# Placement of the sub-key table loads in the step plan of a two-layer HGRN2 / MLA / PEER diffusion step

A Trainium2 kernel in raw Bass, reviewed for correctness before it was run.

## The reference

~~~python
import jax
import jax.numpy as jnp
from jax import lax
import numpy as np
D_MODEL = 1024
BATCH = 1
SEQ = 128
DEPTH = 2
DEC_BATCH = 1
DEC_SEQ = 512
PAST_LEN = 128
GRID_W = 64
EPS = 1e-6
HG_HEADS = 8
HG_DK = 64
HG_DV = 64
HG_CHUNK = 32
FORGET_FLOOR = 1e-6
MLA_HEADS = 8
MLA_Q_LORA = 384
MLA_KV_LORA = 256
MLA_NOPE = 64
MLA_ROPE = 32
MLA_V = 64
MLA_SCALE = (MLA_NOPE + MLA_ROPE) ** -0.5
ROPE_AXIS_DIM = MLA_ROPE // 2
ROPE_BASE = 10000.0
Q_BLOCK = 128
MIX_WIDTH = HG_HEADS * HG_DV + MLA_HEADS * MLA_V
IN_WIDTHS = (HG_HEADS * HG_DK, HG_HEADS * HG_DK, HG_HEADS * HG_DK, HG_HEADS * HG_DV, HG_HEADS * HG_DV, MLA_Q_LORA, MLA_KV_LORA, MLA_ROPE)
IN_WIDTH = 3 * HG_HEADS * HG_DK + 2 * HG_HEADS * HG_DV + MLA_Q_LORA + MLA_KV_LORA + MLA_ROPE
PEER_HEADS = 8
PEER_NKEYS = 128
PEER_EXPERTS = PEER_NKEYS * PEER_NKEYS
PEER_DQ = 256
PEER_TOPK = 16
TOK_BLOCK = 128
kernel_name = 'hymba_hgrn2_mla_peer_diffusion_step'
def rmsnorm(x, g):
    xf = x.astype(jnp.float32)
    y = xf * lax.rsqrt(jnp.mean(xf * xf, axis=-1, keepdims=True) + EPS)
    return (y * g.astype(jnp.float32)).astype(x.dtype)
def hgrn_lower_bounds(logits):
    p = jax.nn.softmax(logits.astype(jnp.float32), axis=1)
    return jnp.cumsum(p, axis=1) - p[:, :1]
def log_forget(z, lb):
    B, L, _ = z.shape
    zf = z.astype(jnp.float32).reshape(B, L, HG_HEADS, HG_DK)
    lb = lb.reshape(HG_HEADS, HG_DK)
    f = lb + (1.0 - lb) * jax.nn.sigmoid(zf)
    return jnp.log(jnp.maximum(f, FORGET_FLOOR))
def chunk_gla(q, logf, v, S0):
    B, L, H, dk = q.shape
    dv = v.shape[-1]
    n_chunks = L // HG_CHUNK
    k = -jnp.expm1(logf)
    def to_chunks(t):
        return jnp.moveaxis(t.astype(jnp.float32).reshape(B, n_chunks, HG_CHUNK, H, t.shape[-1]), 1, 0)
    mask = jnp.tril(jnp.ones((HG_CHUNK, HG_CHUNK), dtype=bool))[None, :, :, None, None]
    def step(S, inp):
        qc, gc, kc, vc = inp
        b = jnp.cumsum(gc, axis=1)
        o_inter = jnp.einsum('bthk,bhkv->bthv', qc * jnp.exp(b), S)
        diff = b[:, :, None] - b[:, None, :]
        decay = jnp.where(mask, jnp.exp(jnp.where(mask, diff, 0.0)), 0.0)
        A = jnp.einsum('bthk,btshk,bshk->bhts', qc, decay, kc)
        o_intra = jnp.einsum('bhts,bshv->bthv', A, vc)
        b_end = b[:, -1]
        S_new = jnp.exp(b_end)[..., None] * S + jnp.einsum('bshk,bshv->bhkv', kc * jnp.exp(b_end[:, None] - b), vc)
        return S_new, o_inter + o_intra
    S_final, o = lax.scan(step, S0.astype(jnp.float32), (to_chunks(q), to_chunks(logf), to_chunks(k), to_chunks(v)))
    return jnp.moveaxis(o, 0, 1).reshape(B, L, H, dv), S_final
def axial_rope_tables(L):
    rows = L // GRID_W
    row = jnp.broadcast_to(jnp.arange(rows)[:, None], (rows, GRID_W)).reshape(L).astype(jnp.float32)
    col = jnp.broadcast_to(jnp.arange(GRID_W)[None, :], (rows, GRID_W)).reshape(L).astype(jnp.float32)
    inv = 1.0 / (ROPE_BASE ** (jnp.arange(0, ROPE_AXIS_DIM, 2, dtype=jnp.float32) / ROPE_AXIS_DIM))
    ang = jnp.concatenate([row[:, None] * inv, col[:, None] * inv], axis=-1)
    return jnp.cos(ang), jnp.sin(ang)
def apply_axial_rope(x, cos, sin):
    half = ROPE_AXIS_DIM // 2
    xr = x.astype(jnp.float32).reshape(x.shape[:-1] + (2, 2, half))
    x1, x2 = xr[..., 0, :], xr[..., 1, :]
    c = cos.reshape(cos.shape[:-1] + (2, half))
    s = sin.reshape(sin.shape[:-1] + (2, half))
    out = jnp.stack([x1 * c - x2 * s, x1 * s + x2 * c], axis=-2)
    return out.reshape(x.shape).astype(x.dtype)
def attend(q_nope, q_pe, k_nope, k_pe, v):
    B, Lq, H, _ = q_nope.shape
    nb = Lq // Q_BLOCK
    def to_blocks(t):
        return jnp.moveaxis(t.reshape(B, nb, Q_BLOCK, H, t.shape[-1]), 1, 0)
    def block(args):
        qn, qp = args
        s = jnp.einsum('bqhd,bkhd->bhqk', qn, k_nope) + jnp.einsum('bqhr,bkr->bhqk', qp, k_pe)
        p = jax.nn.softmax(s.astype(jnp.float32) * MLA_SCALE, axis=-1)
        return jnp.einsum('bhqk,bkhd->bqhd', p.astype(v.dtype), v)
    o = lax.map(block, (to_blocks(q_nope), to_blocks(q_pe)))
    return jnp.moveaxis(o, 0, 1).reshape(B, Lq, H * v.shape[-1])
def mla_kv_up(ckv, w_kvb):
    B, L, _ = ckv.shape
    kv = (ckv @ w_kvb).reshape(B, L, MLA_HEADS, MLA_NOPE + MLA_V)
    return kv[..., :MLA_NOPE], kv[..., MLA_NOPE:]
def peer(h, w_q, sub_keys, u, v):
    B, L, D = h.shape
    tokens = h.reshape(B * L // TOK_BLOCK, TOK_BLOCK, D)
    k1 = sub_keys[0].astype(jnp.float32)
    k2 = sub_keys[1].astype(jnp.float32)
    def block(xb):
        q = (xb @ w_q).astype(jnp.float32).reshape(TOK_BLOCK, PEER_HEADS, 2, PEER_DQ // 2)
        s1 = jnp.einsum('thd,hkd->thk', q[:, :, 0], k1)
        s2 = jnp.einsum('thd,hkd->thk', q[:, :, 1], k2)
        v1, i1 = lax.top_k(s1, PEER_TOPK)
        v2, i2 = lax.top_k(s2, PEER_TOPK)
        cand_s = (v1[..., :, None] + v2[..., None, :]).reshape(TOK_BLOCK, PEER_HEADS, PEER_TOPK * PEER_TOPK)
        cand_i = (i1[..., :, None] * PEER_NKEYS + i2[..., None, :]).reshape(TOK_BLOCK, PEER_HEADS, PEER_TOPK * PEER_TOPK)
        best_s, best_pos = lax.top_k(cand_s, PEER_TOPK)
        idx = jnp.take_along_axis(cand_i, best_pos, axis=-1)
        gate = jax.nn.softmax(best_s, axis=-1)
        ue = u[idx]
        act = jax.nn.gelu(jnp.einsum('td,thkd->thk', xb, ue).astype(jnp.float32), approximate=False)
        ve = v[idx]
        return jnp.einsum('thk,thkd->td', (gate * act).astype(xb.dtype), ve)
    out = lax.map(block, tokens)
    return out.reshape(B, L, D)
def trunk_layer(x, cond, l, P, lb, ctx):
    B, L, _ = x.shape
    mod = jax.nn.silu(cond) @ P['w_ada'][l] + P['b_ada'][l]
    mod = mod[None, None] if cond.ndim == 1 else mod[:, None]
    shift1, scale1, gate1, shift2, scale2, gate2 = jnp.split(mod, 6, axis=-1)
    h = rmsnorm(x, P['norm_mix'][l]) * (1 + scale1) + shift1
    proj = h @ P['w_in'][l]
    split_points = [int(s) for s in np.cumsum(np.array(IN_WIDTHS))[:-1]]
    hq, hff, hfb, hi, hgt, cq, ckv_raw, kpe = jnp.split(proj, split_points, axis=-1)
    q = hq.reshape(B, L, HG_HEADS, HG_DK) * (HG_DK ** -0.5)
    logf_f = log_forget(hff, lb[0, l])
    logf_b = log_forget(hfb, lb[1, l])
    v_in = hi.reshape(B, L, HG_HEADS, HG_DV)
    if ctx is None:
        S0_f = jnp.zeros((B, HG_HEADS, HG_DK, HG_DV), jnp.float32)
        S0_b = S0_f
    else:
        S0_f = ctx[2][:, 0]
        S0_b = ctx[2][:, 1]
    o_f, S_f = chunk_gla(q, logf_f, v_in, S0_f)
    o_b, S_b = chunk_gla(q[:, ::-1], logf_b[:, ::-1], v_in[:, ::-1], S0_b)
    o = rmsnorm(o_f + o_b[:, ::-1], P['hgrn_norm'][l]) * jax.nn.silu(hgt.reshape(B, L, HG_HEADS, HG_DV).astype(jnp.float32))
    hg_out = o.reshape(B, L, HG_HEADS * HG_DV).astype(x.dtype)
    cq = rmsnorm(cq, P['mla_q_norm'][l])
    qf = (cq @ P['mla_wqb'][l]).reshape(B, L, MLA_HEADS, MLA_NOPE + MLA_ROPE)
    q_nope, q_pe = qf[..., :MLA_NOPE], qf[..., MLA_NOPE:]
    ckv = rmsnorm(ckv_raw, P['mla_kv_norm'][l])
    k_nope, v_att = mla_kv_up(ckv, P['mla_wkvb'][l])
    if ctx is None:
        attn = attend(q_nope, q_pe, k_nope, kpe, v_att)
        new_ctx = (ckv, kpe, jnp.stack([S_f, S_b], axis=1))
    else:
        cos, sin = axial_rope_tables(L)
        q_pe = apply_axial_rope(q_pe, cos[:, None], sin[:, None])
        kpe_lat = apply_axial_rope(kpe, cos, sin)
        kn_c, v_c = mla_kv_up(ctx[0], P['mla_wkvb'][l])
        attn = attend(q_nope, q_pe,
                      jnp.concatenate([kn_c.astype(k_nope.dtype), k_nope], axis=1),
                      jnp.concatenate([ctx[1].astype(kpe_lat.dtype), kpe_lat], axis=1),
                      jnp.concatenate([v_c.astype(v_att.dtype), v_att], axis=1))
        new_ctx = None
    mix = jnp.concatenate([hg_out, attn.astype(x.dtype)], axis=-1) @ P['w_out'][l]
    x = x + gate1 * mix
    h2 = rmsnorm(x, P['norm_ffn'][l]) * (1 + scale2) + shift2
    x = x + gate2 * peer(h2, P['peer_wq'][l], P['peer_keys'][l], P['peer_u'][l], P['peer_v'][l])
    return x, new_ctx
def setup_inputs(seed: int = 0) -> dict:
    key = jax.random.key(seed)
    ks = jax.random.split(key, 24)
    nrm = jax.random.normal
    D = D_MODEL
    f32 = jnp.float32
    return {
        'x_prompt': nrm(ks[0], (BATCH, SEQ, D), f32),
        'x_sample': nrm(ks[1], (DEC_BATCH, DEC_SEQ, D), f32),
        'cache_ckv': nrm(ks[2], (DEC_BATCH, DEPTH, PAST_LEN, MLA_KV_LORA), f32),
        'cache_kpe': nrm(ks[3], (DEC_BATCH, DEPTH, PAST_LEN, MLA_ROPE), f32),
        'state_hgrn': 0.5 * nrm(ks[4], (DEC_BATCH, DEPTH, 2, HG_HEADS, HG_DK, HG_DV), f32),
        'c': nrm(ks[5], (DEC_BATCH, D), f32),
        'c_ctx': nrm(ks[6], (D,), f32),
        'w_ada': 0.5 * D ** -0.5 * nrm(ks[7], (DEPTH, D, 6 * D), f32),
        'b_ada': 0.01 * nrm(ks[8], (DEPTH, 6 * D), f32),
        'norm_mix': 1.0 + 0.02 * nrm(ks[9], (DEPTH, D), f32),
        'w_in': D ** -0.5 * nrm(ks[10], (DEPTH, D, IN_WIDTH), f32),
        'hgrn_lb_logits': 0.5 * nrm(ks[11], (2, DEPTH, HG_HEADS * HG_DK), f32),
        'hgrn_norm': 1.0 + 0.02 * nrm(ks[12], (DEPTH, HG_DV), f32),
        'mla_q_norm': 1.0 + 0.02 * nrm(ks[13], (DEPTH, MLA_Q_LORA), f32),
        'mla_wqb': MLA_Q_LORA ** -0.5 * nrm(ks[14], (DEPTH, MLA_Q_LORA, MLA_HEADS * (MLA_NOPE + MLA_ROPE)), f32),
        'mla_kv_norm': 1.0 + 0.02 * nrm(ks[15], (DEPTH, MLA_KV_LORA), f32),
        'mla_wkvb': MLA_KV_LORA ** -0.5 * nrm(ks[16], (DEPTH, MLA_KV_LORA, MLA_HEADS * (MLA_NOPE + MLA_V)), f32),
        'w_out': MIX_WIDTH ** -0.5 * nrm(ks[17], (DEPTH, MIX_WIDTH, D), f32),
        'norm_ffn': 1.0 + 0.02 * nrm(ks[18], (DEPTH, D), f32),
        'peer_wq': D ** -0.5 * nrm(ks[19], (DEPTH, D, PEER_HEADS * PEER_DQ), f32),
        'peer_keys': (PEER_DQ // 2) ** -0.5 * nrm(ks[20], (DEPTH, 2, PEER_HEADS, PEER_NKEYS, PEER_DQ // 2), f32),
        'peer_u': D ** -0.5 * nrm(ks[21], (DEPTH, PEER_EXPERTS, D), f32),
        'peer_v': 0.5 * nrm(ks[22], (DEPTH, PEER_EXPERTS, D), f32),
        'final_norm': 1.0 + 0.02 * nrm(ks[23], (D,), f32),
    }
def reference(x_prompt, x_sample, cache_ckv, cache_kpe, state_hgrn, c, c_ctx,
              w_ada, b_ada, norm_mix, w_in, hgrn_lb_logits, hgrn_norm,
              mla_q_norm, mla_wqb, mla_kv_norm, mla_wkvb, w_out, norm_ffn,
              peer_wq, peer_keys, peer_u, peer_v, final_norm):
    P = {
        'w_ada': w_ada, 'b_ada': b_ada, 'norm_mix': norm_mix, 'w_in': w_in,
        'hgrn_norm': hgrn_norm, 'mla_q_norm': mla_q_norm, 'mla_wqb': mla_wqb,
        'mla_kv_norm': mla_kv_norm, 'mla_wkvb': mla_wkvb, 'w_out': w_out,
        'norm_ffn': norm_ffn, 'peer_wq': peer_wq, 'peer_keys': peer_keys,
        'peer_u': peer_u, 'peer_v': peer_v,
    }
    lb = hgrn_lower_bounds(hgrn_lb_logits)
    xp = x_prompt
    ckvs, kpes, states = [], [], []
    for l in range(DEPTH):
        xp, (ckv_l, kpe_l, st_l) = trunk_layer(xp, c_ctx, l, P, lb, None)
        ckvs.append(ckv_l)
        kpes.append(kpe_l)
        states.append(st_l)
    xs = x_sample
    for l in range(DEPTH):
        xs, _ = trunk_layer(xs, c, l, P, lb, (cache_ckv[:, l], cache_kpe[:, l], state_hgrn[:, l]))
    y_prompt = rmsnorm(xp, final_norm)
    y_sample = rmsnorm(xs, final_norm)
    new_cache_ckv = jnp.stack(ckvs, axis=1)
    new_cache_kpe = jnp.stack(kpes, axis=1)
    new_state_hgrn = jnp.stack(states, axis=1).astype(x_prompt.dtype)
    return (y_prompt, y_sample, new_cache_ckv, new_cache_kpe, new_state_hgrn)
_drawn_inputs = setup_inputs
def setup_inputs(seed=0):
    import zlib
    import numpy as np
    out = dict(_drawn_inputs(seed))
    spreads = {}
    factors = {'cache_ckv': 3.699,
     'cache_kpe': 5.31,
     'state_hgrn': 5.131,
     'b_ada': 2.905,
     'norm_mix': 2.785,
     'hgrn_norm': 6.389,
     'mla_q_norm': 8.0,
     'mla_kv_norm': 2.831,
     'norm_ffn': 9.106,
     'final_norm': 8.222}
    for name, (base, spread) in spreads.items():
        noise = np.random.default_rng([zlib.crc32(name.encode()), seed]).standard_normal(out[name].shape)
        drawn = base * np.exp(spread * noise) if base else spread * noise
        out[name] = jnp.asarray(drawn.astype(out[name].dtype))
    for name, factor in factors.items():
        out[name] = (out[name] * factor).astype(out[name].dtype)
    return out
~~~

## The kernel before

This version failed with a data race:

~~~text
RaceCondition: Single-core race (core 0)
WRITE(wkvb) without proper synchronization with prior op WRITE(wkvb) that updates s_keys to 48, but this WRITE only waited on s_keys >= 32. Both are SDMA packets (numbered per (queue, engine) ring, over the whole run, in the order their producers registered them): prior is packets on HWDGE queue of SP (qSPDynamicHW) engines 0,1,2,3,4,5,6,7,8,9,10,11,12,13,14,15 (#302 on engine 0); current is packets on HWDGE queue of SP (qSPDynamicHW) engines 0,1,2,3,4,5,6,7,8,9,10,11,12,13,14,15 (#303 on engine 0): same ring (engine 0), but no packet from #302 up to (not including) #303 carries DMB or WB, and [cut]
Prior Instruction I-637 :  SP DMACopy wait:S[s_it]>=431 out=[dt.float32@wkvb_set:[[2048, 128], [1, 2048]]] in=[dt.float32@in_keys_set+262144:[[2048, 128], [1, 2048]]] queue=qSPDynamicHW mode=Copy oob_is_err=True cce_op=AluOpType.bypass single_packet=False ant_dge_precooked=True  update:S[s_keys]+=16
Current Instruction I-639 :  SP DMACopy wait:S[s_it]>=440 out=[dt.float32@wkvb_set:[[2048, 128], [1, 2048]]] in=[dt.float32@in_keys_set:[[2048, 128], [1, 2048]]] queue=qSPDynamicHW mode=Copy oob_is_err=True cce_op=AluOpType.bypass single_packet=False ant_dge_precooked=True  update:S[s_keys]+=16
~~~

Parts that the change does not touch are left out, as marked.

~~~python
from contextlib import ExitStack
import numpy as np
import concourse.bass as bass
from concourse import mybir
ALU = mybir.AluOpType
ACT = mybir.ActivationFunctionType
AX = mybir.AxisListType
F32 = mybir.dt.float32
I32 = mybir.dt.int32
U32 = mybir.dt.uint32
U8 = mybir.dt.uint8
P = 128
D = 1024
KC = D // P
DEPTH = 2
EPS = 1e-6
FLOOR = 1e-6
SEQ, DEC, PAST = 128, 512, 128
TILES = (SEQ // P, DEC // P)
PASSES = [(g, l) for l in range(DEPTH) for g in range(2)]
NT = [TILES[g] for g, _ in PASSES]
U0 = [sum(NT[:p]) for p in range(4)]
NU = sum(NT)
H, DK = 8, 64
QL, KVL, ROPE, DQ = 384, 256, 32, 96
SCALE = float(64 + 32) ** -0.5
NK, TOPK = 128, 16
EXPERTS = NK * NK
N_IN, N_OUT, N_WQ = 26, 8, 16
N_ADA, SECT = 48, 8
WR = 3
GR = 10
CU = 2
CV = 2
WG = 16
NG = P // WG
WCH = 2
NCU = H * TOPK // CU
NCV = H * TOPK // CV
LEVELS = (1, 2, 4, 8, 16, 32, 64)
MERGED = 5
LV = len(LEVELS) + 2
BATCHES = [[(0, 1)], [(0, 4)], [(0, 1)], [(0, 3), (3, 4)]]
def masks():
    s, t = np.arange(P)[:, None], np.arange(P)[None, :]
    out = np.zeros((2, 3, P, P), np.int32)
    out[0, 0] = s == t
    for i, c in enumerate(LEVELS[:MERGED]):
        out[(i + 1) // 3, (i + 1) % 3] = (s // (2 * c) == t // (2 * c)) & (s // c % 2 != t // c % 2)
    return out
def modulations(l, lo, hi):
    out = []
    for j in range(lo, hi):
        out.append((("ada", l, j), 1.5))
        if j % (3 * SECT) == 2 * SECT - 1:
            out.append((("adafin", l, j // (3 * SECT)), 1))
    return out
def norms(p, b):
    return [(("norm", p, t, 0), 8) for t in range(*BATCHES[p][b])]
def projections(p, b, lo=0, hi=N_IN):
    t0, t1 = BATCHES[p][b]
    out = [(("inp", p, b, j), 2 * max(1, (t1 - t0) * 0.9)) for j in range(lo, hi)]
    if hi == N_IN:
        out.append((("fgate", p, b), 4))
        out += [(("small", p), 0)] if b == 0 else []
        out += [(("rows", p), 0), (("latn", p), 3 + 3 * NT[p])] if b == len(BATCHES[p]) - 1 else []
    return out
def scans(p, t0, t1):
    return [(("hg", p, t, m), 4) for t in range(t0, t1) for m in range(LV)]
def keys_values(p):
    nt, g = NT[p], PASSES[p][0]
    out = [(("wb", p), 0)]
    if g:
        out += [(("hgS", p), 5)] + [(("hgo", p, t), 2) for t in range(nt)]
    out += [(("latT", p), 3 * nt), (("kn", p), 20 if g else 6), (("va", p), 9 if g else 2), (("keys", p), 0)]
    return out + [(("hgfin", p, t), 4) for t in range(nt)]
def attention(p, t):
    out = [(("q", p, t), 8), (("sc", p, t, 0), 2)]
    for hh in range(H):
        if hh + 1 < H:
            out.append((("sc", p, t, hh + 1), 3))
        out.append((("pv", p, t, hh), 4))
    return out
def queries(p, t):
    out = [(("outp", p, t, i), 5) for i in range(N_OUT // WCH)] + [(("norm", p, t, 1), 10)]
    return out + [(("wq", p, t, i), 5) for i in range(N_WQ // WCH)] + [(("score", p, t), 6)]
def choice(p, t):
    u = U0[p] + t
    return [(("topk", u, hh), 7.5) for hh in range(H)] + [(("soft", u), 2)]
def spread(a, b):
    def placed(steps):
        total, at, out = sum(us for _, us in steps), 0.0, []
        for step, us in steps:
            out.append(((at + us / 2) / total, step))
            at += us
        return out
    merged = sorted([(x, 0, i, step) for i, (x, step) in enumerate(placed(a))]
                  + [(x, 1, i, step) for i, (x, step) in enumerate(placed(b))])
    return [step for _, _, _, step in merged]
def spread_pairs(a, b):
    return [(step, 3) for step in spread(a, b)]
def chosen_and_read(p, t, beside):
    u = U0[p] + t
    heads = choice(p, t)
    share = TOPK // CU
    out = [heads[0], heads[1]]
    for hh in range(2, H):
        out += [(("u", u, c), 2.6) for c in range((hh - 2) * share, (hh - 1) * share)] + [heads[hh]]
    return spread(out + [heads[H]], beside), [(("u", u, c), 1) for c in range((H - 2) * share, NCU)]
def plan():
    def alone(steps):
        return [step for step, _ in steps]
    out = alone(modulations(0, 0, 2 * SECT) + norms(0, 0) + projections(0, 0))
    out += spread(scans(0, 0, 1), modulations(0, 2 * SECT, 3 * SECT))
    out += spread(keys_values(0) + attention(0, 0), modulations(0, 3 * SECT, N_ADA))
    out += alone(queries(0, 0))
    entry = {0: (0, 0, norms(1, 0) + projections(1, 0, 0, 16)), 1: (1, 0, []), 6: (3, 0, [])}
    ahead = {1: keys_values(1) + attention(1, 0) + queries(1, 0)}
    beside_u = {0: projections(1, 0, 16, 20), 1: attention(1, 1),
                2: attention(1, 2) + queries(1, 2) + attention(1, 3),
                3: keys_values(2) + attention(2, 0) + [(("keys", 1), 0)] + queries(1, 3),
                4: norms(3, 0) + projections(3, 0),
                5: norms(3, 1) + projections(3, 1) + scans(3, 3, 4) + keys_values(3)[:6],
                6: attention(3, 1), 7: attention(3, 2) + queries(3, 2), 8: attention(3, 3) + queries(3, 3)}
    beside_v = {0: projections(1, 0, 20) + scans(1, 0, 4),
                1: queries(1, 1) + spread_pairs(choice(1, 1), modulations(1, 0, N_ADA // 2)),
                2: modulations(1, N_ADA // 2, N_ADA) + choice(1, 2) + norms(2, 0) + projections(2, 0) + scans(2, 0, 1),
                3: choice(1, 3) + [(("keys", 2), 0)] + queries(2, 0) + choice(2, 0),
                4: scans(3, 0, 3), 5: keys_values(3)[6:] + attention(3, 0) + queries(3, 0),
                6: queries(3, 1) + choice(3, 1), 7: choice(3, 2), 8: choice(3, 3),
                9: [(("y", u), 3) for u in range(NU - 5, NU - 1)]}
    for u in range(NU):
        out += alone(ahead.get(u, []))
        rest = [(("u", u, c), 1) for c in range(NCU)]
        if u in entry:
            steps, rest = chosen_and_read(*entry[u])
            out += steps
        out += spread(rest, beside_u.get(u, []))
        out.append(("gelu", u))
        out += spread([(("v", u, c), 1) for c in range(NCV)], beside_v[u])
        out.append(("fin", u))
    return out + [("y", NU - 1)]
PLAN = plan()
def token(col):
    return 32 * (col % 4) + col // 4
PLACED = {(g - 1) * WG // CV + 1: g for g in range(2, NG)}
def same_batch(p, t, other):
    return any(t0 <= t < t1 and t0 <= other < t1 for t0, t1 in BATCHES[p])
def raises(step):
    name, a = step[0], step[1:]
    if name == "ada":
        pieces = int(a[1] % SECT > 0) + int(a[1] % SECT == SECT - 1)
        return {"it": 1 + pieces, "ia": 1, "id": pieces}
    if name == "adafin":
        return {"mods": 1}
    if name == "norm":
        n = 4 if a[2] else 2
        return {"ms": 1, "rt": 1, "xn": 1, "tp": n, "te": n}
    if name == "inp":
        return {"it": 1, "ia": 1}
    if name == "hg":
        m = a[2]
        if m == LV - 1:
            return {"it": 1, "ia": 1, "tp": 2, "te": 2, "o": 1, "hk": int(same_batch(a[0], a[1], a[1] + 1))}
        return {"it": 1, "id" if m <= MERGED else "ia": 1, "lv": 1, "hk": int(m == 0 and not same_batch(a[0], a[1] - 1, a[1]))}
    if name == "hgS":
        return {"S": 1}
    if name == "fgate":
        return {"fg": 1}
    if name == "hgfin":
        return {"ms": 1, "rt": 1, "hg": 1}
    if name == "hgo":
        return {"it": 1, "id": 1}
    if name == "keys":
        return {"kl": 1}
    if name == "latn":
        return {"ms": 1, "rt": 1, "cn": 1}
    if name == "latT":
        p = a[0]
        n = 2 * NT[p] + PASSES[p][0]
        return {"tp": n, "te": n}
    if name in ("kn", "va"):
        n = H if name == "kn" else NT[a[0]] + PASSES[a[0]][0]
        return {"it": n, "ia": n}
    if name == "q":
        return {"it": 1, "ia": 1, "tp": 2, "te": 2, "qr": PASSES[a[0]][0]}
    if name == "sc":
        return {"it": 1, "ia": 1, "mx": 1}
    if name == "pv":
        n = 2 if NT[a[0]] + PASSES[a[0]][0] > 4 else 1
        return {"tp": n, "te": n, "pv": 1, "td": 1}
    if name == "outp":
        if a[2] == 0:
            return {"it": 1, "ia": 1, "tp": 2, "te": 2, "wu": WCH}
        return {"it": 1, "id": 1, "wu": WCH - 1} if a[2] == N_OUT // WCH - 1 else {"wu": WCH}
    if name == "wq":
        half = N_WQ // WCH // 2
        return {"it": 1, "ia": 1, "wu": WCH - 1} if a[2] % half == half - 1 else {"wu": WCH}
    if name == "score":
        return {"it": 2, "ia": 2}
    if name == "topk":
        return {"eh": 1}
    if name == "soft":
        return {"tk": 1, "ge": 1, "ix": 1, "tp": 1, "te": 1}
    if name == "u":
        return {"gu": CU}
    if name == "gelu":
        return {"dot": 1, "gl": 1, "wv": 1, "tp": 1, "te": 1, "wz": 2}
    if name == "v":
        return {"gv": CV, "wz": int(a[1] in PLACED)}
    if name == "fin":
        return {"it": 1, "ra": 1, "rb": 1, "ia": 1, "xr": 1}
    if name == "y":
        return {"ms": 1, "rt": 1, "y": 1}
    return {}
def tally():
    out, now = [], {}
    for step in PLAN + [("end",)]:
        out.append(dict(now))
        for name, n in raises(step).items():
            now[name] = now.get(name, 0) + n
    return out
TALLY = tally()
PLACE = {step: k for k, step in enumerate(PLAN)}
def before(k, name):
    return TALLY[k].get(name, 0)
def after(step, name):
    return TALLY[PLACE[step] + 1].get(name, 0)
def weight_tiles():
    out = []
    for k, step in enumerate(PLAN):
        name, a = step[0], step[1:]
        it, wu = before(k, "it"), before(k, "wu")
        if name == "ada":
            srcs = [("w_ada", (a[0], a[1]))]
        elif name == "inp":
            p, _, j = a
            l = PASSES[p][1]
            srcs = [("w_in", (l, j))] if j < N_IN - 1 else [("w_in_tail", (l,))]
        elif name == "outp":
            srcs = [("w_out", (PASSES[a[0]][1], a[2] * WCH + j)) for j in range(WCH)]
        elif name == "wq":
            srcs = [("w_q", (PASSES[a[0]][1], a[2] * WCH + j)) for j in range(WCH)]
        else:
            continue
        for i, (array, index) in enumerate(srcs):
            used = ("wu", wu + i + 1) if i < raises(step).get("wu", 0) else ("it", it + 1)
            out.append((array, index, used, k))
    return out
def gathers():
    out = []
    for k, step in enumerate(PLAN):
        if step[0] in ("u", "v"):
            name = "gu" if step[0] == "u" else "gv"
            ch = CU if step[0] == "u" else CV
            for i in range(ch):
                out.append((step[1], step[2] * ch + i, "peer_" + step[0], (name, before(k, name) + i + 1)))
    return out
WEIGHTS = weight_tiles()
GATHERS = gathers()
GATHER_AT = {}
for _n, _x in enumerate(GATHERS):
    GATHER_AT[_x[2], _x[0], _x[1]] = _n
def build(nc, A, O):
    with ExitStack() as ctx:
        def sb(name, shape, dt=F32):
            return ctx.enter_context(nc.sbuf_tensor(name, shape, dt))
        def ps(name, shape):
            return ctx.enter_context(nc.psum_tensor(name, shape, F32))
        def sem(name):
            return ctx.enter_context(nc.semaphore(name))
        x = sb("x", [P, 5, D])
        gate = sb("gate", [P, D // 2])
        hT = sb("hT", [P, KC, DEC])
        hflat = hT[:, :, :].rearrange("p a b -> p (a b)")
        cqT = hT[:, 0:3, :]
        ckvT = hflat[:, 1536:2816].rearrange("p (a b) -> p a b", a=2)
        mT = hflat[:, 3072:4096].rearrange("p (c t) -> p c t", t=P)
        wring = sb("wring", [P, WR, KC, P])
        wqb = sb("wqb", [P, 3, H * DQ])
        wkvb = sb("wkvb", [P, 2, H * P])
        keysT = wkvb[:, :, :].rearrange("p c (s k) -> p (c s) k", k=NK)
        U = sb("U", [P, 7680])
        sigq = U[:, 0:6144].rearrange("p (a t) -> p a t", t=DEC)
        Kt = U[:, 6144:7168].rearrange("p (d g t) -> p d g t", d=2, t=P)
        wqbf = wqb[:, :, :].rearrange("p a b -> p (a b)")
        QP = wqbf[:, 0:1024].rearrange("p (b g t) -> p b g t", b=2, t=P)
        KX = wqbf[:, 1024:2048].rearrange("p (b g t) -> p b g t", b=2, t=P)
        Pt = wkvb[:, 0, :].rearrange("p (d g t) -> p d g t", d=2, t=P)
        Xt = wkvb[:, 1, :].rearrange("p (d g t) -> p d g t", d=2, t=P)
        Asb = hflat[:, 3072:4096].rearrange("p (a t) -> p a t", t=P)
        hT1 = hflat[:, 2048:3072].rearrange("p (c t) -> p c t", t=P)
        Uc = hflat[:, 0:2048].rearrange("p (d t n) -> p d t n", d=2, t=4)
        kT = U[:, 0:5120].rearrange("p (h k) -> p h k", h=H)
        vatt = U[:, 5120:7680].rearrange("p (a n) -> p a n", n=512)
        V = sb("V", [P, 4, 512])
        att = V
        GT = sb("GT", [P, 4, 512])
        qpT = GT[:, :, :].rearrange("p a b -> p (a b)").rearrange("p (a t) -> p a t", t=P)
        QT = qpT[:, 0:H, :]
        qn = GT[:, :, :].rearrange("p a b -> p (a b)")[:, 1024:1792]
        o = sb("o", [P, 4, 512])
        lat = sb("lat", [P, 2976])
        cq = lat[:, 0:1536].rearrange("p (t n) -> p t n", n=QL)
        ckv = lat[:, 1536:2816].rearrange("p (t n) -> p t n", n=KVL)
        kpe = lat[:, 2816:2976].rearrange("p (t n) -> p t n", n=ROPE)
        SS = lat[:, 0:2048].rearrange("p (a k) -> p a k", k=NK)
        Pn = lat[:, 0:1280].rearrange("p (b k) -> p b k", b=2)
        PT = lat[:, 1280:2560].rearrange("p (b a t) -> p b a t", b=2, t=P)
        idxf = lat[:, 2816:2944]
        xn = sb("xn", [P, D])
        rt = xn[:, 0:512].rearrange("p (i n) -> p i n", i=4)
        KTn = xn[:, :].rearrange("p (d g t) -> p d g t", d=2, t=P)
        ring = sb("ring", [P, GR, D])
        h2 = sb("h2", [P, 2, D])
        wz = sb("wz", [P, 2 * 32 * WG + 32])
        wvT = sb("wvT", [P, P])
        S = sb("S", [P, 2, 4, DK])
        ident = sb("ident", [P, P])
        mk = sb("mk", [P, 6, P], U8)
        one = sb("one", [P, 1])
        Dt = sb("Dt", [P, 2, 4, 4])
        rope = sb("rope", [P, 2, 4, 16])
        cond = sb("cond", [P, KC, 2])
        cond32 = sb("cond32", [P, KC, 32])
        pick2 = sb("pick2", [P, 2])
        part = hflat[:, 2816:3072].rearrange("p (b n) -> p b n", b=2)
        bada = sb("bada", [P, DEPTH, N_ADA])
        nrm = sb("nrm", [P, DEPTH, 2, KC])
# ... lines 330 to 382 left out
        C = {name: sem("s_" + name) for name in (
# ... lines 384 to 423 left out
        CONST = 16 * len(consts)
# ... lines 425 to 428 left out
        def halves(arr, d, c):
            return arr[:, d].rearrange("p g (n two c) -> p (g n) two c", two=2, c=c)
        def state_in(t, d, nt):
            first = t == 0 if d == 0 else t == nt - 1
            src = S[:, d].rearrange("p g n -> p (g n)") if first else Uc[:, d, t - 1 if d == 0 else t + 1]
            return src.rearrange("p (g n) -> p g n", n=DK)
        block = ctx.enter_context(nc.Block())
        @block.sync
        def _(sp):
# ... lines 438 to 440 left out
            for k, step in enumerate(PLAN):
# ... lines 442 to 468 left out
                elif name == "wb":
# ... lines 470 to 474 left out
                    if not g:
# ... lines 476 to 480 left out
                        sp.dma_start(O["kpe"][l], kpe[:, 0, :]).then_inc(s_out, 16)
                elif name == "keys":
                    sp.wait_ge(C["it"], before(k, "it"))
                    sp.dma_start(keysT, A["keys"][PASSES[a[0]][1]]).then_inc(s_keys, 16)
                elif name == "y":
                    i = a[0] - (NU - 5)
# ... lines 487 to 520 left out
        def _(pe):
# ... lines 522 to 649 left out
            def keys_T(k, p):
                keys = (NT[p] + PASSES[p][0]) * P
                pe.wait_ge(s_wb, 32 * (p + 1))
                for hh in range(H):
                    b = pair("ia")
                    for k0 in range(0, keys, 512):
                        kn = min(512, keys - k0)
                        for c in range(2):
                            ins = nc.tensor.matmul(b[0:64, k0:k0 + kn], wkvb[:, c, hh * P:hh * P + 64],
                                                   ckvT[:, c, k0:k0 + kn], start=(c == 0), stop=(c == 1))
                    ins.then_inc(C["it"], 1)
            def values(k, p):
                w4 = wkvb[:, :, :].rearrange("p c (h n) -> p c h n", h=H)
                for t in range(NT[p] + PASSES[p][0]):
# ... lines 664 to 668 left out
                    ins.then_inc(C["it"], 1)
            def queries(k, p, t):
                b = pair("ia")
                for half in range(2):
# ... lines 673 to 682 left out
            def scores(k, p, t, hh):
                keys = (NT[p] + PASSES[p][0]) * P
                b = pair("ia")
                for k0 in range(0, keys, 512):
                    kn = min(512, keys - k0)
                    ins = nc.tensor.matmul(b[:, k0:k0 + kn], QT[0:DQ, hh, :], kT[0:DQ, hh, k0:k0 + kn],
                                           start=True, stop=True)
                ins.then_inc(C["it"], 1)
# ... lines 691 to 784 left out
            pe.wait_ge(s_zero, 2)
            do = {"norm": norm, "inp": project, "hg": recurrence, "hgo": from_state, "latT": latents_T, "kn": keys_T,
                  "va": values, "q": queries, "sc": scores, "pv": head, "outp": output, "wq": peer_queries, "score": sub_key_scores,
                  "ada": modulation, "soft": soft, "gelu": gelu, "v": sum_v, "fin": finish}
            for k, step in enumerate(PLAN):
# ... lines 790 to 792 left out
        def _(act):
# ... lines 794 to 829 left out
            def project(k, p, b, j):
                g = PASSES[p][0]
                t0, t1 = BATCHES[p][b]
                nt, w = t1 - t0, (t1 - t0) * P
                src = got_pair(before(k, "it"))
                nat = src.rearrange("p (t n) -> p t n", n=P)[:, 0:nt, :]
                cols = slice(t0 * P, t1 * P)
                if j < 4:
# ... lines 838 to 902 left out
            def keys_T(k, p):
                keys = (NT[p] + PASSES[p][0]) * P
                for hh in range(H):
                    copy(kT[0:64, hh, 0:keys], got_pair(before(k, "it") + hh)[0:64, 0:keys]).then_inc(C["ia"], 1)
            def values(k, p):
                for t in range(NT[p] + PASSES[p][0]):
                    copy(vatt[:, t, :], got_pair(before(k, "it") + t)[:, 0:512]).then_inc(C["ia"], 1)
            def queries(k, p, t):
                b = got_pair(before(k, "it"))
                act.wait_ge(C["hg"], before(k, "hg"))
# ... lines 913 to 916 left out
            def scores(k, p, t, hh):
                keys = (NT[p] + PASSES[p][0]) * P
                b = got_pair(before(k, "it"))
                if hh == 0:
# ... lines 921 to 923 left out
                if u:
                    act.wait_ge(C["td"], H * (u - 1) + hh + 1)
                nc.scalar.activation(Pn[:, hh % 2, 0:keys], b[:, 0:keys], ACT.Exp, scale=SCALE, bias=nb[:, hh % 2, :],
                                     accum_out=es[:, hh:hh + 1]).then_inc(C["ia"], 1)
            def head(k, p, t, hh):
# ... lines 929 to 992 left out
            do = {"ada": modulation, "norm": norm, "inp": project, "hg": recurrence, "hgfin": out_norm,
                  "latn": latents, "latT": latents_T,
                  "kn": keys_T, "va": values, "q": queries, "sc": scores, "pv": head, "outp": output,
                  "wq": peer_queries, "score": sub_key_scores, "soft": soft, "gelu": gelu, "v": sum_v, "fin": finish,
                  "y": result}
# ... lines 998 to 1001 left out
        def _(dve):
# ... lines 1003 to 1093 left out
            def states(k, p):
                nt = NT[p]
                dve.wait_ge(s_sw, 16 * n_small(p))
                dve.wait_ge(C["ia"], after(("hg", p, nt - 1, LV - 1), "ia"))
                tmp = xn[:, 0:512].rearrange("p (d g n) -> p d g n", d=2, n=DK)
                for i in range(nt - 1):
                    tb_ = nt - 1 - i
                    old = S[:, :, :, :] if i == 0 else both(state_in(i, 0, nt), state_in(tb_, 1, nt))
                    new = both(Uc[:, 0, i], Uc[:, 1, tb_]).rearrange("p d (g n) -> p d g n", n=DK)
                    decay = both(Dt[:, 0, i], Dt[:, 1, tb_]).unsqueeze(3).to_broadcast([P, 2, 4, DK])
                    link(v.tensor_tensor(tmp, old, decay, ALU.mult))
                    ins = v.tensor_tensor(new, tmp, new, ALU.add)
                    if i + 1 < nt - 1:
                        link(ins)
                ins.then_inc(C["S"], 1)
# ... lines 1109 to 1141 left out
            def latents(k, p):
                g, nt = PASSES[p][0], NT[p]
                dve.wait_ge(s_sw, 16 * n_small(p))
                dve.wait_ge(s_row, 32 * (p + 1))
                link(v.memset(st8[:, 1, :], 1.0))
                for t in range(nt):
                    link(v.tensor_tensor_reduce(xn[:, 0:QL], cq[:, t, :], cq[:, t, :], 1.0 / QL, EPS, ALU.mult, ALU.add,
                                                st8[:, 1, t:t + 1]))
                    ins = v.tensor_tensor_reduce(xn[:, 0:KVL], ckv[:, g + t, :], ckv[:, g + t, :], 1.0 / KVL, EPS,
                                                 ALU.mult, ALU.add, st8[:, 1, 4 + t:5 + t])
                    if t + 1 < nt:
                        link(ins)
                ins.then_inc(C["ms"], 1)
                dve.wait_ge(C["rt"], before(k, "rt") + 1)
                link(v.reciprocal(st8[:, 3, :], st8[:, 2, :]))
                for t in range(nt):
                    v.scalar_tensor_tensor(cq[:, t, :], cq[:, t, :], st8[:, 3, t:t + 1], qrow[:, :], ALU.mult, ALU.mult)
                    ins = v.scalar_tensor_tensor(ckv[:, g + t, :], ckv[:, g + t, :], st8[:, 3, 4 + t:5 + t], kvrow[:, :],
                                                 ALU.mult, ALU.mult)
                if g:
                    link(ins)
                    for a in range(nt):
                        vec = kpe[:, 1 + a, :].rearrange("p (x two n) -> p x two n", x=2, two=2)
                        ins = rotate(vec, 2, rope[:, 0, a, :].rearrange("p (x n) -> p x n", x=2),
                                     rope[:, 1, a, :].rearrange("p (x n) -> p x n", x=2))
                        if a + 1 < nt:
                            link(ins)
                ins.then_inc(C["cn"], 1)
            def queries(k, p, t):
                if not PASSES[p][0]:
                    return
# ... lines 1173 to 1182 left out
            def scores(k, p, t, hh):
                keys = (NT[p] + PASSES[p][0]) * P
                n = before(k, "it")
                dve.wait_ge(C["it"], n + 1)
                dve.wait_ge(C["ia"], before(k, "ia") - 1)
                link(v.tensor_reduce(mx[:, hh % 2, :], pp[:, n % 2, 0:keys], AX.X, ALU.max))
                v.tensor_scalar(nb[:, hh % 2, :], mx[:, hh % 2, :], -SCALE, None, ALU.mult).then_inc(C["mx"], 1)
            def head(k, p, t, hh):
# ... lines 1191 to 1326 left out
            do = {"norm": norm, "fgate": forget, "hg": recurrence, "hgS": states, "hgo": from_state, "hgfin": out_norm, "latn": latents,
                  "q": queries, "sc": scores, "pv": head, "outp": output, "topk": topk, "soft": soft, "u": dots, "gelu": gelu,
                  "fin": finish, "y": result, "ada": modulation, "adafin": modulation_end}
            for k, step in enumerate(PLAN):
                if step[0] in do:
                    do[step[0]](k, *step[1:])
def kernel(**inputs):
# ... lines 1334 to 1347 left out
    arrays = {
# ... lines 1349 to 1369 left out
        "wkvb": np.ascontiguousarray(f["mla_wkvb"].reshape(DEPTH, 2, P, H * P).transpose(0, 2, 1, 3)),
        "keys": np.ascontiguousarray(f["peer_keys"].transpose(0, 4, 2, 1, 3).reshape(DEPTH, P, 2 * H, NK)),
        "cache_ckv": f["cache_ckv"][0], "cache_kpe": f["cache_kpe"][0],
        "state": np.ascontiguousarray(f["state_hgrn"][0].reshape(DEPTH, 2, 4, P, DK).transpose(0, 3, 1, 2, 4)),
# ... lines 1374 to 1377 left out
    A = {k: nc.dram_tensor(f"in_{k}", v.shape, mybir.dt.from_np(v.dtype), kind="ExternalInput").ap()
         for k, v in arrays.items()}
    O = {k: nc.dram_tensor(f"out_{k}", s, F32, kind="ExternalOutput").ap() for k, s in outs.items()}
# ... lines 1381 to 1386 left out
~~~

## The change

`keysT` shares its memory with `wkvb`, the latent up-projection weights, so each pass must load the PEER sub-keys after its keys and values are built and before its scores are taken. The change takes the load out of `keys_values` and puts a `("keys", p)` step directly before the `queries` group that first needs it. Layer 0's table is loaded again before `queries(1, 3)`, because pass 2 has used `wkvb` in between. Every load then has a reader before the next load, and the PE's progress count orders the loads.

~~~diff
--- before.py
+++ after.py
@@ -71,9 +71,9 @@
     nt, g = NT[p], PASSES[p][0]
     out = [(("wb", p), 0)]
     if g:
         out += [(("hgS", p), 5)] + [(("hgo", p, t), 2) for t in range(nt)]
-    out += [(("latT", p), 3 * nt), (("kn", p), 20 if g else 6), (("va", p), 9 if g else 2), (("keys", p), 0)]
+    out += [(("latT", p), 3 * nt), (("kn", p), 20 if g else 6), (("va", p), 9 if g else 2)]
     return out + [(("hgfin", p, t), 4) for t in range(nt)]
 def attention(p, t):
     out = [(("q", p, t), 8), (("sc", p, t, 0), 2)]
     for hh in range(H):
@@ -112,11 +112,11 @@
         return [step for step, _ in steps]
     out = alone(modulations(0, 0, 2 * SECT) + norms(0, 0) + projections(0, 0))
     out += spread(scans(0, 0, 1), modulations(0, 2 * SECT, 3 * SECT))
     out += spread(keys_values(0) + attention(0, 0), modulations(0, 3 * SECT, N_ADA))
-    out += alone(queries(0, 0))
+    out += alone([(("keys", 0), 0)] + queries(0, 0))
     entry = {0: (0, 0, norms(1, 0) + projections(1, 0, 0, 16)), 1: (1, 0, []), 6: (3, 0, [])}
-    ahead = {1: keys_values(1) + attention(1, 0) + queries(1, 0)}
+    ahead = {1: keys_values(1) + attention(1, 0) + [(("keys", 1), 0)] + queries(1, 0)}
     beside_u = {0: projections(1, 0, 16, 20), 1: attention(1, 1),
                 2: attention(1, 2) + queries(1, 2) + attention(1, 3),
                 3: keys_values(2) + attention(2, 0) + [(("keys", 1), 0)] + queries(1, 3),
                 4: norms(3, 0) + projections(3, 0),
@@ -125,9 +125,9 @@
     beside_v = {0: projections(1, 0, 20) + scans(1, 0, 4),
                 1: queries(1, 1) + spread_pairs(choice(1, 1), modulations(1, 0, N_ADA // 2)),
                 2: modulations(1, N_ADA // 2, N_ADA) + choice(1, 2) + norms(2, 0) + projections(2, 0) + scans(2, 0, 1),
                 3: choice(1, 3) + [(("keys", 2), 0)] + queries(2, 0) + choice(2, 0),
-                4: scans(3, 0, 3), 5: keys_values(3)[6:] + attention(3, 0) + queries(3, 0),
+                4: scans(3, 0, 3), 5: keys_values(3)[6:] + attention(3, 0) + [(("keys", 3), 0)] + queries(3, 0),
                 6: queries(3, 1) + choice(3, 1), 7: choice(3, 2), 8: choice(3, 3),
                 9: [(("y", u), 3) for u in range(NU - 5, NU - 1)]}
     for u in range(NU):
         out += alone(ahead.get(u, []))
~~~

## The check

The check is the build for the chip, then a run in the instruction-level simulator with its race detector on. The run must end, and the outputs must be finite and agree with the reference within bounds. The ways it can end:

A. it passes
B. a data race: two accesses to the same memory (SBUF, PSUM or DRAM) that nothing orders, a PSUM bank conflict among them
C. a semaphore race: a wait that different increments can meet, or an increment or clear that is not ordered with a wait and can change what the wait sees
D. deadlock or hang: instructions wait on each other for ever, whether the build finds the cycle, the simulator stops, or the run times out
E. NaN or inf turns up in an output or on the way
F. wrong values: finite, but they differ from the reference by more than the check allows
G. a read of memory that was never written or still holds another tile's data, or an access out of bounds
H. the build refuses the kernel: no space, an operand or instruction that the hardware rules do not allow, or a check of the builder such as low-precision accumulation
I. the chip stops the program with an error

## The review, before the run

**`wkvb` / `keysT` loads.** There are now five loads, which bring `s_keys` to 16, 32, 48, 64 and 80: keys 0, keys 1, keys 1 again, keys 2, keys 3. The Trainium skill (DMA: Bandwidth & Descriptors) says that sharing a queue does not order two DMAs, so each pair needs a semaphore chain.
- After each `wb`: `keys_T` waits `s_wb >= 32 * (p + 1)`, its matmuls raise `it`, and SP waits `sp.wait_ge(C["it"], before(k, "it"))`. Ordered.
- Second keys 1, then keys 2: score(1,3) lies between them and raises `it` twice, and keys 2 waits for that count. The reported pair is gone, since `keys_values(2)` no longer loads keys 2. This assumes that the left-out score code waits on 16 times the `kl` count, the evident purpose of `"kl"`.
- Contents: keys 1 gives layer 0 for (1,3), and keys 2 gives layer 1 for (2,0). Scans write `Pt`/`Xt` only after score(0,0), score(1,2) and score(2,0). Safe.

**Plan mechanics.** A keys step has weight 0, so `spread` keeps every other step in its old order. `keys_values(3)` is `wb`, `hgS`, four `hgo`, then the rest, so the cut at 6 still holds. `it`, `ia`, `tp` and `te` counts are unchanged.

**Deadlock.** At a keys step SP waits only for earlier PE steps. PE needs the keys only at `score`, after `outp` and `wq`. The three-slot weight ring gives no visible cycle.

**Other reuse around pass 2.**
- `att` and `o` are presumably indexed by tile: (2,0) would use row 0 and (1,3) row 3. Safe.
- `kT`/`vatt` in `U` are overwritten by `projections(2, 0)`, after attention(1,3). Safe.
- `h2` has two slots. queries(2,0), u = 5, reuses the slot of u = 3 after that unit's dots. Safe by plan order.

**Least trusted: `lat` between score and choice.** Three views overlap:
- `SS = lat[:, 0:2048]`, sized for 16 score rows of 128
- `Pn = lat[:, 0:1280]`
- `PT = lat[:, 1280:2560]`

A tile's scores must survive in `SS` until its `topk` steps, with no attention between. Checking each tile:
- (0,0), (1,0), (3,0): `choice` in `entry` follows `queries`. Safe.
- (1,1), (3,1), (2,0): `queries` then `choice` in one `beside_v`. Safe.
- (1,3): attention(2,0) comes before `queries(1, 3)`, and `choice(1, 3)` opens `beside_v[3]`. Safe.
- (3,2), (3,3): `queries` ends `beside_u` and `choice` opens `beside_v`. Safe.
- (1,2): `2: attention(1, 2) + queries(1, 2) + attention(1, 3)`, while `choice(1, 2)` comes only in `beside_v[2]`. Not safe.

In the last case score(1,2) fills `SS`. Then eight `sc(1, 3, hh)` steps write `Pn[:, hh % 2, 0:keys]` with `keys` = (4 + 1) * 128 = 640. They cover columns 0 to 1279, which are score rows 0 to 9. `PT` covers the remaining rows, 10 to 15. The `topk` steps of u = 3 then rank softmax numerators and their transposes instead of sub-key scores.

No race need be raised: `mx`, which DVE raises after its wait on `ia`, can order ACT's overwrites behind its earlier writes, and DVE reads after working through attention(1,3). Indices stay within 0 to 127 per sub-key, so the gathers remain legal and the values finite. The 128 sample tokens of tile 2 get wrong experts in layer 0, and layer 1 carries the error to the other sample tokens. The earlier run stopped at a race before outputs were compared, so it could not reveal this.

The score and `topk` bodies are not shown. A copy of the scores held outside `lat` would clear this suspicion, but no shown buffer fits. Waits after the old stopping point are likewise only partly visible.

Chances: A 26%, B 10%, C 2%, D 4%, E 1%, F 54%, G 1%, H 1%, I 1%.

Forecast: F

## The result

The version gave wrong values.

~~~text
output 0 (1, 128, 1024): relative error 2.918e-05 (under 2e-2 is asked for); farthest at (0, 63, 624): 10.358687400817871 for 10.364069938659668
output 1 (1, 512, 1024): relative error 4.665e-01 (under 2e-2 is asked for); farthest at (0, 341, 803): -27.259794235229492 for 41.452091217041016
output 2 (1, 2, 128, 256): relative error 5.900e-06 (under 2e-2 is asked for); farthest at (0, 1, 53, 234): -0.3113694190979004 for -0.31111207604408264
output 3 (1, 2, 128, 32): relative error 6.225e-06 (under 2e-2 is asked for); farthest at (0, 1, 54, 14): -3.6903696060180664 for -3.6902167797088623
output 4 (1, 2, 2, 8, 64, 64): relative error 7.868e-06 (under 2e-2 is asked for); farthest at (0, 1, 1, 4, 15, 46): -1.0589570999145508 for -1.0592076778411865
~~~

## The repair

A later version passed the same check. Against the failing version:

~~~diff
--- before.py
+++ after.py
@@ -111,19 +111,19 @@
     def alone(steps):
         return [step for step, _ in steps]
     out = alone(modulations(0, 0, 2 * SECT) + norms(0, 0) + projections(0, 0))
     out += spread(scans(0, 0, 1), modulations(0, 2 * SECT, 3 * SECT))
     out += spread(keys_values(0) + attention(0, 0), modulations(0, 3 * SECT, N_ADA))
     out += alone([(("keys", 0), 0)] + queries(0, 0))
     entry = {0: (0, 0, norms(1, 0) + projections(1, 0, 0, 16)), 1: (1, 0, []), 6: (3, 0, [])}
     ahead = {1: keys_values(1) + attention(1, 0) + [(("keys", 1), 0)] + queries(1, 0)}
     beside_u = {0: projections(1, 0, 16, 20), 1: attention(1, 1),
-                2: attention(1, 2) + queries(1, 2) + attention(1, 3),
+                2: attention(1, 2) + attention(1, 3) + queries(1, 2),
                 3: keys_values(2) + attention(2, 0) + [(("keys", 1), 0)] + queries(1, 3),
                 4: norms(3, 0) + projections(3, 0),
                 5: norms(3, 1) + projections(3, 1) + scans(3, 3, 4) + keys_values(3)[:6],
                 6: attention(3, 1), 7: attention(3, 2) + queries(3, 2), 8: attention(3, 3) + queries(3, 3)}
     beside_v = {0: projections(1, 0, 20) + scans(1, 0, 4),
                 1: queries(1, 1) + spread_pairs(choice(1, 1), modulations(1, 0, N_ADA // 2)),
                 2: modulations(1, N_ADA // 2, N_ADA) + choice(1, 2) + norms(2, 0) + projections(2, 0) + scans(2, 0, 1),
                 3: choice(1, 3) + [(("keys", 2), 0)] + queries(2, 0) + choice(2, 0),
                 4: scans(3, 0, 3), 5: keys_values(3)[6:] + attention(3, 0) + [(("keys", 3), 0)] + queries(3, 0),
~~~

## Why

The fault is the order of steps in an entry of `beside_u` that the change did not touch: `2: attention(1, 2) + queries(1, 2) + attention(1, 3)`. The matching choice of experts comes later, in `beside_v[2]`, whose list holds `choice(1, 2)` after the modulations.

Three of the views that share the front of `lat` matter here:
- `SS = lat[:, 0:2048]`, 16 rows of 128 columns
- `Pn = lat[:, 0:1280]`, two buffers of 640
- `PT = lat[:, 1280:2560]`, two buffers of 5 × 128

For pass 1 the key count is (4 + 1) × 128 = 640. The order of events for sample tile 2 is then:
1. `queries(1, 2)` ends with `score`, which fills `SS` with the tile's sub-key scores.
2. `attention(1, 3)` runs eight heads. Each `sc` step writes `Pn[:, hh % 2, 0:keys]`. Head 6 is the last writer of columns 0 to 639 (score rows 0 to 4), and head 7 of columns 640 to 1279 (rows 5 to 9). The transposed probabilities in `PT` lie over rows 10 to 15.
3. `choice(1, 2)` runs its `topk` steps over what is now in `SS`. Tile 2 picks experts and gates from tile 3's attention numerators.

No access need be unordered, because the plan gives every engine the same wrong sequence and the semaphore waits are counted from that sequence. The run duly ended without a race report. The values stayed finite, since softmax numerators are finite and any picked position is still a valid expert.

The output fits this account. Only output 1, `y_sample`, is wrong, with 4.665e-01 against 2e-2. The other four come from the prompt stream and sit between about 6e-6 and 3e-5. The farthest element is at token 341, which lies in tile 2 (tokens 256 to 383). The error is not confined to that tile in principle, because layer 1 mixes all sample tokens through attention and the scans.

The repair is one line: `2: attention(1, 2) + attention(1, 3) + queries(1, 2),`. Now `score` for tile 2 comes after every `Pn` and `PT` write of tile 3, and `choice(1, 2)` follows with no attention between. Attention for tile 3 reads keys and values that are already built, so it does not need `queries(1, 2)` first. This is a cure: the live range of the scores no longer contains a write to `Pn` or `PT`.

The diff under review has nothing to do with this fault. It moved the `("keys", p)` loads, and the earlier race on `wkvb` did not come back. The same entry of `beside_u` stood in the version before, but that run stopped at the race and its outputs were never compared.

The bodies of `score` and `topk`, and the write into `PT`, are in lines left out. That scores live in `SS` rests on its shape and on the repair. The part each clobbered row played in the error was not measured.

## On a chip

The fault should give wrong experts on a chip too, with no error to be expected, because the plan itself puts tile 3's attention between writing and reading tile 2's scores. This rests on the code and the simulator's result; no chip run is shown.

## The review in hindsight

The review forecast the right letter and named the right line. The deciding step was to take `SS` as a live range from `score` to `topk` and test every tile against the plan. That singled out (1,2), with 640 keys giving columns 0 to 1279 for `Pn` and the rest for `PT`. It was also right that the overwrite need not raise a race.

One gap did no harm here. The rule applied was "with no attention between", but `cq`, `ckv` and `kpe` are views of `lat` too. A full check has to cover the projections that write them. In this plan they fall outside the live range. For tile (0,0) only projections 0 to 15 run beside the choice, while `cq` begins at column 2560, which is projection 20. For (1,2), `projections(2, 0)` follows `choice(1, 2)`.

## What to carry to other kernels

When one buffer carries several views, list every write and read of each view in the order of the schedule, and check every instance, since here the plan let the scores of only one of the ten tiles be overwritten. A clean race report says nothing about a value overwritten in good order; a comparison with a reference, or a reading of the schedule, can show it. After a repair that clears an early stop, review the unchanged schedule as well, because the earlier run never reached the output comparison.
